# A change to a kernel

A Trainium2 kernel in raw Bass. Each change is traced through the code before it is run; then its result is given, and at the end why.

## The inputs

From the reference program:

~~~python
D_MODEL = 1024
BATCH = 1
SEQ = 256
DEPTH = 2
CHUNK = 64
N_A_LAYERS = DEPTH // 2
N_B_LAYERS = DEPTH - N_A_LAYERS
MIX_WIDTH = D_MODEL
MEM_TOKENS = 256
MEM_HEADS = 4
MEM_WIDTH = D_MODEL // 4
MEM_HEAD_DIM = MEM_WIDTH // MEM_HEADS
A_WIDTH = MIX_WIDTH - MEM_WIDTH
A_HEADS = 4
A_HEAD_DIM = A_WIDTH // A_HEADS
A_CONV = 4
B_HEAD_DIM = 64
B_HEADS = A_WIDTH // B_HEAD_DIM
B_WIDTH = B_HEADS * B_HEAD_DIM
BAND_CHUNKS = 9
BAND = BAND_CHUNKS * CHUNK
KV_PAD = BAND - CHUNK
MAX_REL = 128
REL_SIZE = MAX_REL + CHUNK
D_FF = ((8 * D_MODEL // 3 + 127) // 128) * 128
FFN_CONV = 3
A_IN = 4 * A_WIDTH + 2 * A_HEADS + MEM_WIDTH
B_IN = B_WIDTH + MEM_WIDTH
EPS = 1e-6
GRID_W = 64
CTX_LEN = 256
NA_HEADS = 8
NA_HEAD_DIM = 64
NA_WIDTH = NA_HEADS * NA_HEAD_DIM
NA_KH = 8
NA_KW = 16
HG_HEADS = 4
HG_KEY_DIM = 128
HG_VAL_DIM = 128
HG_KEY = HG_HEADS * HG_KEY_DIM
HG_VAL = HG_HEADS * HG_VAL_DIM
HG_CHUNK = 32
D_FF_2 = 2816
CONV_W = 3
N_EVEN = (DEPTH + 1) // 2
N_ODD = DEPTH // 2
def setup_inputs(seed=0):
    out = dict(first_inputs(seed))
    for name, value in second_inputs(seed + 1).items():
        if name != "x":
            out[name + "_2"] = value
    return out
def setup_inputs(seed=0):
    import zlib
    import numpy as np
    out = dict(_drawn_inputs(seed))
    spreads = {}
    factors = {'a_conv_b': 6.293,
     'ffn_conv_b': 3.687,
     'norm_mix_w_2': 4.556,
     'norm_ffn_w_2': 5.873,
     'na_rpb_2': 8.0,
     'hg_lb_logits_2': 8.0,
     'hg_norm_w_2': 8.0,
     'od_conv_b_2': 64.0,
     'ffn_conv_b_2': 8.0,
     'final_norm_w_2': 8.228}
    for name, (base, spread) in spreads.items():
        noise = np.random.default_rng([zlib.crc32(name.encode()), seed]).standard_normal(out[name].shape)
        drawn = base * np.exp(spread * noise) if base else spread * noise
        out[name] = __import__('jax').numpy.asarray(drawn.astype(out[name].dtype))
    for name, factor in factors.items():
        out[name] = (out[name] * factor).astype(out[name].dtype)
    return out
~~~

## The kernel

This version passes the check below. Parts that the changes do not touch are left out, as marked.

~~~python
import concourse.bass as bass
from concourse import mybir
from contextlib import ExitStack
FP = mybir.dt.float32
FR = mybir.dt.float32r
U32 = mybir.dt.uint32
ACT = mybir.ActivationFunctionType
ALU = mybir.AluOpType
AXX = mybir.AxisListType.X
P = 128
D = 1024
KB = D // P
T = 256
EPS = 1e-6
FF = 2816
NI = FF // 256
RING = 3
# ... lines 18 to 20 left out
HGH = 4
CH = 32
NCH = T // CH
STREAM = [
# ... lines 25 to 28 left out
    ("ada_b", 16, "ada", None), ("b_out", 4, "fm", "mix"), ("ffn1", 3 * NI, "ffn", "lat"),
    ("e_ff", 2, "fm2", "both"), ("e_fb", 2, "fm2", "both"), ("e_hi", 2, "tm2", "both"),
    ("e_hq", 2, "fm", "lat"), ("e_hg", 2, "fm", "lat"), ("ada_h", 24, "ada", None),
    ("e_nq", 2, "fm", "lat"), ("e_nk", 2, "fm2", "both"), ("e_nv", 2, "tm2", "both"),
# ... lines 33 to 35 left out
class Job:
    def __init__(self, unit, kind, half, src, number, banked):
        self.unit, self.kind, self.half, self.src = unit, kind, half, src
        self.number, self.banked = number, banked
def plan():
    jobs, unit, number, banked, last, ada, seen = {}, 0, 0, 0, [], {}, 0
    for name, units, kind, src in STREAM:
        out = []
        if kind == "ada":
            ada[name] = seen
            seen += units
        for u in range(units):
            for half in range(2 if kind.endswith("2") else 1):
                fills = kind != "ada" and not (kind == "ffn" and ffn_kind(u) == "down")
                out.append(Job(unit + u, kind, half, src, number, banked if fills else None))
                number += 1
                banked += fills
            last.append(number)
        jobs[name] = out
        unit += units
    return jobs, unit, last, ada
def ffn_kind(u):
    if u < 2:
# ... lines 59 to 65 stand in the diff
               ("fin_w2", 8), ("a_conv", 60), ("a_head", 6), ("ffn_conv", 4 * NI * 8), ("od_conv", 32),
               ("ada_b", 96), ("hg_lb", 16), ("hg_w", 4), ("cc", 16), ("gate_b", 8)]:
    VECS[_n] = (_at, _w)
    _at += _w
# ... lines 70 to 76 stand in the diff
HCONS = {"m_f": (0, T), "m_b": (T, T), "scan_f": (512, 512), "scan_b": (1024, 512)}
def build(nc, io, out):
    JN = JOBS
    with ExitStack() as ctx:
        def sb(name, shape, dt=FP):
            return ctx.enter_context(nc.sbuf_tensor(name, shape, dt))
        def sem(name):
            return ctx.enter_context(nc.semaphore(name))
        raw = [sb(f"raw{i}", [P, 2048]) for i in range(RING)]
        whi = [sb(f"whi{i}", [P, 2048], FR) for i in range(RING)]
        wlo = [sb(f"wlo{i}", [P, 2048], FR) for i in range(RING)]
        x = sb("x", [P, KB, T])
        t = sb("t", [P, KB, T])
        h_hi = sb("h_hi", [P, KB, 512], FR)
        h_lo = sb("h_lo", [P, KB, 512], FR)
        mix_hi = sb("mix_hi", [P, KB, T], FR)
        mix_lo = sb("mix_lo", [P, KB, T], FR)
        hd_hi = sb("hd_hi", [P, 2, T], FR)
        hd_lo = sb("hd_lo", [P, 2, T], FR)
        vec = sb("vec", [P, NVEC])
        con = sb("con", [P, NCON])
        ones = sb("ones", [P, T])
        gw = sb("gw", [P, KB, 8])
        lb = sb("lb", [P, 4, 2, HGH])
        rs = sb("rs", [P, T])
# ... lines 102 to 107 stand in the diff
        arena = sb("arena", [P, arena_floats])
        def area(at, *shape):
            n = 1
            for s in shape:
                n *= s
            assert at + n <= arena_floats, (at, n)
            a = arena[:, at:at + n]
            if len(shape) == 1:
                return a
            if len(shape) == 2:
                return a.rearrange("p (a b) -> p a b", b=shape[1])
            return a.rearrange("p (a b c) -> p a b c", b=shape[1], c=shape[2])
        def idle(at, *shape):
            a = t[:].rearrange("p k n -> p (k n)")[:, at:at + (shape[0] * shape[1] if len(shape) > 1 else shape[0])]
# ... lines 122 to 126 left out
        small = [sb(f"small{i}", [P, 4]) for i in range(3)]
        s_dec = [sb(f"s_dec{i}", [P, NCH]) for i in range(2)]
# ... lines 129 to 160 left out
        hg = area(7168, HGH, T)
# ... lines 162 to 179 left out
        def vc(name, c=0, n=1):
            at = VECS[name][0] + c
            return vec[:, at:at + n]
        def cn(name):
            if name in HCONS:
                return idle(*HCONS[name])
            at, w = CONS[name]
            return con[:, at:at + w]
        def psum(name):
            return ctx.enter_context(nc.psum_tensor(name, [P, 512], FP))
        L = [psum("L0"), psum("L1")]
        Dn = [psum(f"D{i}") for i in range(4)]
# ... lines 192 to 197 stand in the diff
                        t=bufs[1], q=q[pr:pr + 64, h // 2, qb * P:qb * P + P], k=k(slice(pr, pr + 64), h // 2, w))
        def memory_tiles(layer, q):
            return [tile(h, qb, q, lambda p, c, w: mkv[p, layer, 0, c * T:c * T + w], T,
                         [mkv[:, layer, 1, kb * 256 + h * 64:kb * 256 + h * 64 + 64] for kb in range(2)],
# ... lines 202 to 213 left out
        raw_full = [sem(f"raw_full{i}") for i in range(RING)]
        unit_hi, unit_lo = sem("unit_hi"), sem("unit_lo")
        job_done, job_evac = sem("job_done"), sem("job_evac")
# ... lines 217 to 223 stand in the diff
            "ml_post", "ml_rv", "ml_rs", "ml_h", "mix_hi_done", "mix_lo_done", "ffn_act", "hdh_done", "hdl_done", "down_done",
            "at_sc", "at_max", "at_exp", "at_nrm", "at_tp", "at_pt", "at_o", "bias_ready", "hgf_sig", "hgq_silu",
            "lb_in", "lb_exp", "hg_fg", "hg_g", "hg_b", "hg_bd", "hg_e", "hg_kd", "hg_att", "hg_kdt",
            "hg_am", "hg_u", "hg_st", "hg_o", "hg_sq", "hg_ss", "hg_rv", "hg_rs", "hg_h", "od_h")}
        MIX = {"ml": 2, "memA": 4, "B": 12, "hg": 16, "na": 20, "od": 24}
# ... lines 229 to 232 left out
        def evacuated(name):
            j = JOBS[name][0]
            return j.banked
        def finished(name):
            return JOBS[name][-1].number + 1
        block = ctx.enter_context(nc.Block())
        @block.sync
        def _(sp):
            for v in range(RING):
                sp.dma_start(raw[v][:], io["units"][v]).then_inc(raw_full[v], 16)
            whole = NU // RING
            with sp.Fori(1, whole) as g:
                for r in range(RING):
                    sp.wait_ge(unit_lo, RING * g + (r + 1 - RING))
                    sp.dma_start(raw[r][:], io["units"][bass.ds(RING * g + r, 1)].rearrange("a p n -> (a p) n")) \
                        .then_inc(raw_full[r], 16)
            for v in range(whole * RING, NU):
                sp.wait_ge(unit_lo, v - RING + 1)
                sp.dma_start(raw[v % RING][:], io["units"][v]).then_inc(raw_full[v % RING], 16)
            for k in range(KB):
                sp.wait_ge(R["t_done"], KB * N_FINAL + k + 1)
# ... lines 254 to 256 left out
        def _(gp):
# ... lines 258 to 265 left out
            nc.gpsimd.memset(ones[:], 1.0).then_inc(R["ones_set"], 1)
            gp.wait_ge(ld["con"], 16)
            for h in range(MH):
                gp.wait_ge(R["ml_e"], h + 1)
                for c in (0, T):
                    nc.gpsimd.tensor_tensor(m_e[:, c:c + P], m_e[:, c:c + P], cn("causal"), ALU.mult) \
                        .then_inc(R["ml_mask"], 1)
                for j in JOBS["ada_a"][2 * h:2 * h + 2]:
                    lo(j)
            gp.wait_ge(R["rs_done"], 3)
# ... lines 276 to 281 left out
            for j in JOBS["ada_b"]:
# ... lines 283 to 287 left out
            for j in JOBS["ada_h"]:
# ... lines 289 to 292 left out
                    gp.dma_start(nbias[64 - 64 * half:128 - 64 * half, 6 * h:6 * h + 6, :],
                                 windows(io["nax"][h, 1 - half, 0:64], [[1, 64], [127, 6], [1, 64]])) \
                        .then_inc(ld["nbias"], 16)
# ... lines 296 to 309 stand in the diff
                for n, j in enumerate(JOBS[name]):
                    upto(j.unit + 2)
                    if after:
                        act.wait_ge(job_evac, j.banked + 1)
                        after(n, j)
            def square(src, i):
                A.activation(sq[:, 2 * i:2 * i + 2, :], src[:, 2 * i:2 * i + 2, :], ACT.Square) \
                    .then_inc(R["sq_done"], 1)
            def root():
                stats[0] += 1
                act.wait_ge(R["rv_done"], stats[0])
                A.activation(rs[:], var[:], ACT.Sqrt).then_inc(R["rs_done"], 1)
# ... lines 322 to 326 left out
            def apply(shift=None, col=0, before=None):
                base = KB * applied[0]
                applied[0] += 1
                if before:
                    act.wait_ge(job_done, before)
                for k in range(KB):
                    act.wait_ge(R["t_done"], base + k + 1)
                    dst = h_hi[:, k, col:col + T]
                    if shift is None:
                        A.activation(dst, t[:, k, :], ACT.Copy).then_inc(R["h_hi_done"], 1)
                    else:
                        A.activation(dst, t[:, k, :], ACT.Identity, bias=shift(k)).then_inc(R["h_hi_done"], 1)
            def ffn_parts(n):
                return lambda i: (R["x_ready"], 4 * n + i + 1)
            def attention(tl, t0, g0, ahead=False):
                n = len(tl)
                for i in range(n + 5):
                    if i < n:
# ... lines 345 to 348 left out
                        A.activation(a["p"][g % 3][:, 0:a["w"]], SB_[g % 3][:, 0:a["w"]], ACT.Exp,
                                     bias=small[g % 3][:, 0:1], accum_out=small[g % 3][:, 1:2]) \
                            .then_inc(R["at_exp"], 1)
                    if 0 <= i - 2 < n:
# ... lines 353 to 356 left out
                        A.activation(a["t"][g % 2][:, 0:a["w"]], PT_[g % 2][:, 0:a["w"]], ACT.Copy) \
                            .then_inc(R["at_pt"], 1)
                    if i >= 4 and (i - 4) % 4 == 3:
                        gg = (i - 4) // 4
                        act.wait_ge(R["at_o"], t0 + i - 3)
# ... lines 362 to 367 stand in the diff
                def wh(r, i):
                    s = (u0 + r) % RING
                    act.wait_ge(raw_full[s], i * 16 + 16 * ((u0 + r) // RING + 1))
                    act.wait_ge(job_done, i * 3 + (j0 + r - RING + 1))
                    A.activation(whi[s][:], raw[s][:], ACT.Copy).then_inc(unit_hi, 1)
                def gate(i):
                    act.wait_ge(job_evac, i * 2 + (b0 + 1))
                    A.activation(f_s, f_y, func).then_inc(R["ffn_act"], 1)
                def hidden(i, down):
                    act.wait_ge(job_evac, i * 2 + (b0 + 2))
                    if down is not None:
                        act.wait_ge(job_done, down)
                    A.activation(hd_hi[:], f_h, ACT.Copy).then_inc(R["hdh_done"], 1)
                upto(u0 + 2)
                gate(0)
                upto(u0 + 3)
                hidden(0, None)
                upto(u0 + 4)
                gate(1)
                upto(u0 + 5)
                upto(u0 + 6)
# ... lines 389 to 395 left out
                made[0] = u0 + 3 * (NI - 1) + 1
                i = NI - 1
                upto(u0 + 3 * i + 1)
# ... lines 399 to 408 left out
            A.activation(h_hi[:, :, T:512], t[:], ACT.Copy).then_inc(R["ctx_hi"], 1)
# ... lines 410 to 414 left out
            A.activation(sc[:].rearrange("p k n -> p (k n)"), vc("cc", 0, 16), ACT.Silu).then_inc(R["cc_ready"], 1)
            act.wait_ge(R["cc_ready"], 1)
            A.activation(sc_hl[:, :, 0:2], sc[:], ACT.Copy).then_inc(R["sc_hi"], 1)
# ... lines 418 to 423 left out
            def q_silu(n, j):
                dst = (aq if n < 3 else ak)[:, 2 * (n % 3):2 * (n % 3) + 2, :]
                A.activation(dst, m_y[n % 2], ACT.Silu).then_inc(R["q_silu"], 1)
            def o_sig(n, j):
                dst = ao[:, 2 * n:2 * n + 2, :]
                A.activation(dst, dst, ACT.Sigmoid).then_inc(R["o_sig"], 1)
            jobs("a_qk", q_silu)
            act.wait_ge(R["gate_in"], 1)
            A.activation(g_row[0:4, 2, :], g_row[0:4, 2, :], ACT.Exp).then_inc(R["gate_e"], 1)
            act.wait_ge(R["gate_e"], 1)
            A.activation(g_row[0:4, 2, :], g_row[0:4, 2, :], ACT.Ln, bias=1.0).then_inc(R["gate_l"], 1)
            jobs("a_v")
            act.wait_ge(R["row_ready"], 1)
            A.activation(g_row[0:4, 5, :], g_row[0:4, 5, :], ACT.Exp, scale=-1.0).then_inc(R["em_exp"], 1)
            jobs("a_o", o_sig)
            jobs("a_qm")
            for h in range(MH + 1):
                if h < MH:
# ... lines 442 to 444 left out
                    A.activation(m_e, m_arg, ACT.Exp).then_inc(R["ml_e"], 1)
                if h:
                    _, _, pr = pieces(h - 1)
                    act.wait_ge(R["ml_num"], h)
                    if h > 1:
                        act.wait_ge(R["ml_ss"], h - 1)
                    A.activation(m_sq[:, 0, :], Dn[2][:, 0:T], ACT.Square).then_inc(R["ml_sq"], 1)
# ... lines 452 to 457 stand in the diff
                act.wait_ge(R["ml_h"], 4 * i + 4)
                A.activation(mix_hi[:, 3 * i:3 * i + 3, :], m_hm[:, 3 * i:3 * i + 3, :], ACT.Copy) \
                    .then_inc(R["mix_hi_done"], 1)
# ... lines 461 to 466 left out
            apply(before=finished("ffn0"))
            jobs("kv_k")
            jobs("kv_v")
            apply(before=finished("kv_v"))
# ... lines 471 to 478 left out
            applied[0] += 1
            stat(ctxx, lambda i: (ld["ctx"], 16))
            act.wait_ge(R["mod_ready"], 1)
            apply(lambda k: mod[:, 0, k, 1:2], T)
            stat(x, lambda i: (R["t_done"], KB * 5 + 2 * i + 2))
            apply(lambda k: mod[:, 0, k, 0:1])
            def f_sig(d):
                def run(n, j):
                    A.activation(hf[d][:, n, :], hf[d][:, n, :], ACT.Sigmoid).then_inc(R["hgf_sig"], 1)
                return run
            def hq_silu(dst):
                def run(n, j):
                    A.activation(dst[:, 2 * n:2 * n + 2, :], dst[:, 2 * n:2 * n + 2, :], ACT.Silu) \
# ... lines 492 to 499 left out
            A.activation(lb[:, 0:2], lb[:, 0:2], ACT.Exp).then_inc(R["lb_exp"], 1)
            ada0 = JOBS["ada_h"][0].unit
            for e in range(2 * HGH + 2):
                s = e % 2
                if e < 2 * HGH:
                    act.wait_ge(R["hg_fg"], e + 1)
                    A.activation(s_b[s], s_fg[s], ACT.Ln).then_inc(R["hg_g"], 1)
                if 0 < e <= 2 * HGH:
                    act.wait_ge(R["hg_att"], e)
                    A.activation(s_kt.rearrange("p a b -> p (a b)"), Dn[1][:], ACT.Copy).then_inc(R["hg_kdt"], 1)
                if 0 < e < 2 * HGH:
                    upto(ada0 + 3 * e)
                if e < 2 * HGH:
                    act.wait_ge(R["hg_b"], e + 1)
                    if e > 1:
                        act.wait_ge(R["hg_o"], e - 1)
                    A.activation(s_q[s], s_b[s][:, 0:T], ACT.Exp).then_inc(R["hg_e"], 1)
                    A.activation(s_k[s], s_b[s][:, 0:T], ACT.Exp, scale=-1.0).then_inc(R["hg_e"], 1)
                    ends = s_b[s][:, CH - 1:T:CH] if s == 0 else s_b[s][:, 0:T:CH]
                    A.activation(s_dec[s][:], ends, ACT.Exp).then_inc(R["hg_e"], 1)
                    act.wait_ge(R["hg_bd"], e + 1)
                    A.activation(s_bd[s], s_bd[s], ACT.Exp).then_inc(R["hg_e"], 1)
                    if e:
                        upto(ada0 + 3 * e + 1)
                if e >= 2 and e % 2 == 0:
                    h = e // 2 - 1
                    act.wait_ge(R["hg_o"], e)
                    A.activation(hf[0][:, h, 0:T], L[h % 2][:, 0:T], ACT.Square).then_inc(R["hg_sq"], 1)
                if e >= 3 and e % 2 == 1:
                    h = (e - 3) // 2
                    act.wait_ge(R["hg_rv"], h + 1)
                    A.activation(rs[:], var[:], ACT.Sqrt).then_inc(R["hg_rs"], 1)
                    act.wait_ge(R["hg_h"], h + 1)
                    A.activation(mix_hi[:, 4 + h, :], hf[0][:, h, T:512], ACT.Copy).then_inc(R["mix_hi_done"], 1)
# ... lines 534 to 539 stand in the diff
            attention(T_N, len(T_A) + len(T_B), 10)
            jobs("e_out", lambda n, j: square(x, n))
            root()
            apply(lambda k: mod[:, 0, 24 + k, 0:1])
# ... lines 544 to 546 left out
            apply(lambda k: mod[:, 1, k, 0:1])
            jobs("o_b")
            def o_round(n, j):
                if n % 2:
                    act.wait_ge(R["od_h"], n // 2 + 1)
                    A.activation(mix_hi[:, n - 1:n + 1, :], ocv, ACT.Copy).then_inc(R["mix_hi_done"], 1)
# ... lines 553 to 555 left out
            apply(lambda k: mod[:, 1, 24 + k, 0:1])
# ... lines 557 to 559 left out
        def _(dve):
            V = nc.vector
            steps, made, stats, applied, rounded = [0], [0], [0], [0], [0]
            def step(ins):
                ins.then_inc(dve_step, 1)
                steps[0] = steps[0] + 1
            def sync():
                dve.wait_ge(dve_step, steps[0])
            def lo(v):
                dve.wait_ge(unit_hi, v + 1)
                V.tensor_tensor(wlo[v % RING][:], raw[v % RING][:], whi[v % RING][:].bitcast(FP), ALU.subtract) \
                    .then_inc(unit_lo, 1)
            def upto(v):
                while made[0] <= min(v, NU - 1) and made[0] not in ADA_UNITS:
                    lo(made[0])
                    made[0] += 1
            def past_ada(name):
                assert made[0] == JOBS[name][0].unit
                made[0] = JOBS[name][-1].unit + 1
                dve.wait_ge(unit_lo, made[0])
# ... lines 580 to 582 left out
            def jobs(name, evac, after={}):
                for n, j in enumerate(JOBS[name]):
                    upto(j.unit + 2)
                    dve.wait_ge(job_done, j.number + 1)
# ... lines 587 to 591 left out
            def stat(dim=D):
                dve.wait_ge(R["ss_done"], stats[0] + 1)
# ... lines 594 to 596 left out
                V.reciprocal(var[:], var[:]).then_inc(R["rv_done"], 1)
            def apply(g, src=None, dst=None, shift=None, col=0, before=None, to_h=True):
                src = x if src is None else src
                dst = t if dst is None else dst
                dve.wait_ge(R["rs_done"], stats[0])
                if before:
                    dve.wait_ge(job_done, before)
                for k in range(KB + 1):
                    if k < KB:
                        V.scalar_tensor_tensor(dst[:, k, :], src[:, k, :], g(k), rs[:], ALU.mult, ALU.mult) \
                            .then_inc(R["t_done"], 1)
                    if to_h and k:
                        q = k - 1
                        dve.wait_ge(R["h_hi_done"], rounded[0] + q + 1)
# ... lines 611 to 664 left out
            def ffn(name, f, offsets, gate=None):
                j0, u0, b0 = JOBS[name][0].number, JOBS[name][0].unit, JOBS[name][0].banked
                at = VECS["ffn_conv"][0] + 8 * NI * f
                g_bank, u_bank = L[b0 % 2], L[(b0 + 1) % 2]
                def wl(r, i):
                    s = (u0 + r) % RING
                    dve.wait_ge(unit_hi, i * 3 + (u0 + r + 1))
                    V.tensor_tensor(wlo[s][:], raw[s][:], whi[s][:].bitcast(FP), ALU.subtract).then_inc(unit_lo, 1)
# ... lines 673 to 677 left out
                def convolve(i, g_job):
                    dve.wait_ge(job_done, g_job + 1)
                    conv(f_y, pair(g_bank[:]), [tap(i, n) for n in range(3)], tap(i, 3), offsets) \
                        .then_inc(job_evac, 1)
                def multiply(i, u_job):
                    dve.wait_ge(job_done, u_job + 1)
# ... lines 684 to 718 left out
                for n in range(4):
                    if n < 3:
                        dve.wait_ge(R["down_done"], 3 * f + n + 1)
                    else:
                        dve.wait_ge(job_done, finished(name))
                    if gate is None:
                        dst = x[:, 2 * n:2 * n + 2, :]
                        V.tensor_tensor(dst, dst, pair(Dn[n][:]), ALU.add).then_inc(R["x_ready"], 1)
# ... lines 727 to 736 left out
            dve.wait_ge(R["ctx_hi"], 1)
            V.tensor_tensor(h_lo[:, :, T:512], t[:], h_hi[:, :, T:512].bitcast(FP), ALU.subtract) \
                .then_inc(R["ctx_lo"], 1)
            upto(1)
            dve.wait_ge(R["sc_hi"], 1)
            V.tensor_tensor(sc_hl[:, :, 2:4], sc[:], sc_hl[:, :, 0:2].bitcast(FP), ALU.subtract) \
                .then_inc(R["sc_lo"], 1)
# ... lines 744 to 751 left out
            def qk_conv(n, j, b):
                if n >= 2:
                    dve.wait_ge(R["q_silu"], n - 1)
                at = VECS["a_conv"][0] + 10 * n
# ... lines 756 to 852 left out
            attention(T_A, 0, 0, MIX["ml"], "ada_a")
# ... lines 854 to 858 left out
            apply(lambda k: vc("kv_g", k), before=finished("ffn0"))
            jobs("kv_k", lambda n, j, b: V.tensor_copy(bk[:, 2 * n:2 * n + 2, :], pair(b[:])))
            jobs("kv_v", lambda n, j, b: V.tensor_copy(bv[:, :, 256 * n:256 * n + 256], pair(b[:])))
            apply(lambda k: vc("mix_g", KB + k), before=finished("kv_v"))
# ... lines 863 to 867 left out
            attention(T_B, len(T_A), 2, MIX["memA"], "ada_b")
            residual("b_out")
            stat()
# ... lines 871 to 882 stand in the diff
                                                 vc(name, at, KB), ALU.add, ALU.mult)
                    if n == len(gains) - 1:
                        ins.then_inc(R["mod_ready"], 1)
                    else:
                        step(ins)
                dve.wait_ge(R["mod_ready"], layer + 1)
# ... lines 889 to 892 left out
            apply(lambda k: gain[:, 0, k:k + 1], src=ctxx, shift=lambda k: mod[:, 0, k, 1:2], col=T)
            stat()
            dve.wait_ge(R["h_lo_done"], rounded[0])
            apply(lambda k: gain[:, 1, k:k + 1], shift=lambda k: mod[:, 0, k, 0:1])
# ... lines 897 to 908 left out
            step(V.tensor_tensor(lb[:, 3], lb[:, 0], lb[:, 1], ALU.add))
# ... lines 910 to 919 left out
            dve.wait_ge(R["hgf_sig"], 2 * HGH)
# ... lines 921 to 928 left out
            def forget(e):
                h, d = e // 2, e % 2
                V.tensor_scalar(s_fg[d], hf[d][:, h, :], lb[:, 3, d, h:h + 1], lb[:, 2, d, h:h + 1],
                                ALU.mult, ALU.add).then_inc(R["hg_fg"], 1)
# ... lines 933 to 1015 left out
            V.tensor_tensor(nbias, nbias, cn("na").unsqueeze(1).to_broadcast([P, 48, 64]), ALU.add) \
# ... lines 1017 to 1029 left out
            def short_conv(n):
                dve.wait_ge(job_evac, JOBS["o_cu"][2 * n + 1].banked + 1)
                at = VECS["od_conv"][0] + 8 * n
                if n:
                    dve.wait_ge(R["mix_lo_done"], MIX["na"] + n)
# ... lines 1035 to 1038 left out
                dve.wait_ge(R["mix_hi_done"], MIX["na"] + n + 1)
                V.tensor_tensor(mix_lo[:, 2 * n:2 * n + 2, :], ocv, mix_hi[:, 2 * n:2 * n + 2, :].bitcast(FP),
                                ALU.subtract).then_inc(R["mix_lo_done"], 1)
            for n, j in enumerate(JOBS["o_cu"]):
                upto(j.unit + 2)
                dve.wait_ge(job_done, j.number + 1)
# ... lines 1045 to 1055 left out
        def _(pe):
            mm = nc.tensor.matmul
            stats, h_in = [0], [0]
# ... lines 1059 to 1062 left out
            def job(j, first=False, h_base=None):
                s = j.unit % RING
                w = [r[s][:].rearrange("p (k n) -> p k n", n=256) for r in (whi, wlo)]
                rows = (mix_hi, mix_lo) if j.src == "mix" else (h_hi, h_lo)
                c0, cw = {"lat": (0, T), "mix": (0, T), "ctx": (T, T), "both": (0, 512)}[j.src]
                pe.wait_ge(unit_lo, j.unit + 1)
# ... lines 1069 to 1071 left out
                for part in range(1 if j.kind == "fm2" else 2):
                    for k in range(KB):
                        if first and part == 0 and h_base is not None:
# ... lines 1075 to 1083 left out
                        else:
                            dst = b[:, part * 256:part * 256 + 256]
                            at = (c0 if j.kind == "tm" else j.half * T) + part * P
                            W = [q[:, k, at:at + P] for q in rows]
                            H = [q[:, k, :] for q in w]
                        ins = mm3(dst, W, H, k == 0, k == KB - 1)
                ins.then_inc(job_done, 1)
            def jobs(name, fresh=False, after={}):
                for n, j in enumerate(JOBS[name]):
                    job(j, n == 0, h_in[0] if fresh else None)
                    if n == 0 and fresh:
# ... lines 1095 to 1110 stand in the diff
                for k in (2 * i, 2 * i + 1):
                    ins = mm(N0[:, 0:T], ones[:, 0:P], sq[:, k, :], start=k == 0, stop=k == KB - 1)
                if i == 3:
                    ins.then_inc(R["ss_done"], 1)
                    stats[0] += 1
# ... lines 1116 to 1122 left out
            def attention(tl, t0, g0, mixbase, ada=None):
                n = len(tl)
                for i in range(n + 3):
                    if i < n:
# ... lines 1127 to 1130 left out
                        ins = mm(b[:, 0:a["w"]], a["q"], a["k"], start=True, stop=a["bias"] is None)
                        if a["bias"] is not None:
                            ins = mm(b[:, 0:a["nb"]], cn("flip"), a["bias"], start=False, stop=True)
                        ins.then_inc(R["at_sc"], 1)
                    if 0 <= i - 2 < n:
# ... lines 1136 to 1139 left out
                        for kb in range(a["w"] // P):
                            ins = nc.tensor.transpose(PT_[g % 2][:, kb * P:kb * P + P],
                                                      a["p"][g % 3][:, kb * P:kb * P + P], ident)
                        ins.then_inc(R["at_tp"], 1)
                    if i >= 3:
# ... lines 1145 to 1150 left out
                        dst = OB[(g0 + gg) % 2][pr:pr + 64, c:c + P]
                        for kb, v in enumerate(a["v"]):
                            ins = mm(dst, v, a["t"][g % 2][:, kb * P:kb * P + P], start=kb == 0,
                                     stop=kb == len(a["v"]) - 1)
# ... lines 1155 to 1160 stand in the diff
                def chunk(r, i, which):
                    s = (u0 + r) % RING
                    pe.wait_ge(unit_lo, i * 3 + (u0 + r + 1))
                    pe.wait_ge(job_evac, i * 2 + (b0 + which - 1))
                    b = L[(b0 + which) % 2]
                    w = [q[s][:].rearrange("p (k n) -> p k n", n=256) for q in (whi, wlo)]
# ... lines 1167 to 1170 left out
                    ins.then_inc(job_done, 1)
                def down(r, i, first=False):
                    s = (u0 + r) % RING
                    pe.wait_ge(unit_lo, i * 3 + (u0 + r + 1))
                    pe.wait_ge(R["hdl_done"], i + f * NI)
                    w = [q[s][:].rearrange("p (k n) -> p k n", n=D) for q in (whi, wlo)]
# ... lines 1177 to 1182 left out
                    ins.then_inc(job_done, 1)
                def last_down():
                    s = (u0 + 3 * NI - 1) % RING
                    pe.wait_ge(unit_lo, u0 + 3 * NI)
                    pe.wait_ge(R["hdl_done"], NI * (f + 1))
                    w = [q[s][:].rearrange("p (k n) -> p k n", n=D) for q in (whi, wlo)]
# ... lines 1189 to 1195 left out
                    ins.then_inc(job_done, 1)
# ... lines 1197 to 1211 left out
            pe.wait_ge(R["ctx_lo"], 1)
            jobs("mk0")
            pe.wait_ge(R["ones_set"], 1)
# ... lines 1215 to 1241 left out
            def scores(h):
# ... lines 1243 to 1245 left out
                mm(Dn[1][:, 0:T], sel, g_row[0:4, 4, :], start=True, stop=True)
                mm(Dn[1][:, T:512], sel, g_row[0:4, 5, :], start=True, stop=True)
                for sb_, (c, w) in enumerate(((0, T), (T, P))):
                    q0 = T - w
                    mm(Dn[0][:, c:c + w], ak[:, full, sb_ * P:sb_ * P + P], aq[:, full, q0:T],
                       start=True, stop=False)
                    ins = mm(Dn[0][:, c:c + w], ak[hp, half, sb_ * P:sb_ * P + P], aq[hp, half, q0:T],
                             start=False, stop=True)
                ins.then_inc(R["ml_s"], 1)
            def weighted(dst, lhs):
                mm(dst, lhs(0), m_p[:, 0:T], start=True, stop=False)
                return mm(dst[:, P:T], lhs(1), m_p[:, T:T + P], start=False, stop=True)
            pe.wait_ge(R["em_ready"], 1)
            pe.wait_ge(R["q_silu"], 6)
            pe.wait_ge(R["sc_lo"], 1)
            scores(0)
            for h in range(MH):
# ... lines 1263 to 1266 left out
                    scores(h + 1)
                if h:
                    pe.wait_ge(R["ml_post"], h)
# ... lines 1270 to 1280 stand in the diff
            pe.wait_ge(R["mix_lo_done"], MIX["memA"])
            residual("a_out")
            ffn("ffn0", 0)
# ... lines 1284 to 1289 left out
            attention(T_B, len(T_A), 2, MIX["memA"], "ada_b")
# ... lines 1291 to 1303 left out
            def head_sums(h):
                pe.wait_ge(R["hg_sq"], h + 1)
                mm(N0[:, 0:T], ones[:, 0:P], hf[0][:, h, 0:T], start=True, stop=True).then_inc(R["hg_ss"], 1)
            for e in range(2 * HGH):
                h, d = e // 2, e % 2
                pe.wait_ge(R["hg_kd"], e + 1)
                for tb in range(2):
                    mm(Dn[0][:, tb * P:tb * P + P], s_k[d][:, tb * P:tb * P + P], s_q[d][:, tb * P:tb * P + P],
                       start=True, stop=True)
                for b in range(4):
                    ins = nc.tensor.transpose(Dn[1][:, b * P:b * P + P], s_bd[d][:, b * P:b * P + P], ident)
                ins.then_inc(R["hg_att"], 1)
                modulate("ada_h", 3 * e)
# ... lines 1317 to 1319 left out
                for tb in range(2):
                    mm(Dn[1][:, 0:P], s_kt[:, 2 + tb, :], hv[:, 2 + tb, h * P:h * P + P], start=tb == 0,
                       stop=tb == 1)
                for tb in range(2):
                    ins = mm(Dn[2 + tb][:], s_kt[:, tb, :], s_vb[:, tb, :], start=True, stop=True)
                ins.then_inc(R["hg_u"], 1)
                modulate("ada_h", 3 * e + 1)
# ... lines 1327 to 1330 left out
                for tb in range(2):
                    mm(L[h % 2][:, tb * P:tb * P + P], hv[:, tb, h * P:h * P + P], s_am[d][:, tb * P:tb * P + P],
                       start=d == 0 and tb == 0, stop=False, skip_group_check=True)
                for c in range(NCH):
                    ins = mm(L[h % 2][:, c * CH:c * CH + CH], s_st[:, c, :], s_q[d][:, c * CH:c * CH + CH],
                             start=False, stop=d == 1 and c == NCH - 1, skip_group_check=True)
# ... lines 1337 to 1342 stand in the diff
            jobs("e_nv")
            pe.wait_ge(job_evac, evacuated("e_out"))
            pe.wait_ge(R["bias_ready"], 3)
            attention(T_N, len(T_A) + len(T_B), 10, MIX["hg"])
            pe.wait_ge(R["mix_lo_done"], MIX["na"])
# ... lines 1348 to 1354 left out
def kernel(**inputs):
    import numpy as np
    import concourse.bacc as bacc
    from concourse.bass_utils import run_bass_kernel_spmd as run
    a = {k: np.asarray(v) for k, v in inputs.items()}
    def rows(m):
        return np.ascontiguousarray(m.T.reshape(KB, P, -1).transpose(1, 0, 2))
    def cols(v):
        v = v.reshape(v.shape[:-1] + (-1, P))
        return np.moveaxis(v, -1, 0)
# ... lines 1365 to 1378 left out
    ada = [units(a["ada_w_2"][l]) for l in range(2)]
# ... lines 1380 to 1391 left out
    def taps(w, b, order):
        return np.concatenate([cols(w[list(order)]).transpose(0, 2, 1), cols(b)[:, :, None]], axis=2)
# ... lines 1394 to 1396 left out
    parts = {
# ... lines 1398 to 1402 left out
        "ffn_conv": np.stack(ffn_taps, 1),
        "od_conv": taps(a["od_conv_w_2"][0], a["od_conv_b_2"][0], CENTRED),
        "ada_b": cols(a["ada_b_2"]), "hg_lb": cols(a["hg_lb_logits_2"]), "hg_w": cols(a["hg_norm_w_2"][0]),
        "cc": cols(np.stack([a["c_2"][0], a["c_ctx_2"]])).transpose(0, 2, 1),
        "gate_b": np.broadcast_to(a["a_gate_b"][0], (P, 8)),
    }
    vecs = np.concatenate([parts[n].reshape(P, -1) for n in VECS], axis=1)
    i = np.arange(P)
    q, k = i[:, None], i[None, :]
    same = (q // CH) == (k // CH)
    f32 = np.float32
    scan_f, scan_b = np.ones((P, 512), f32), np.ones((P, 512), f32)
# ... lines 1415 to 1419 left out
    start = np.clip(c - 8, 0, 48)[:, None]
    cc = np.arange(64)[None, :]
    consts = {
# ... lines 1423 to 1428 stand in the diff
    hcons = np.concatenate([consts[n] for n in HCONS], axis=1)
    relx = np.pad(a["b_rel_bias"][0][:, ::-1], ((0, 0), (127, 193)), mode="edge")
    nax = np.pad(a["na_rpb_2"][0][:, 4:11, :], ((0, 0), (0, 0), (48, 48)))
    arrays = {
        "x": rows(a["x"][0]), "mem": rows(a["mem"][0]), "ctx": rows(a["ctx_2"][0]),
        "vecs": vecs, "cons": cons, "gate": wa[:, 3072:3080].reshape(KB, P, 8).transpose(1, 0, 2),
        "units": np.concatenate(stream), "hcons": hcons, "relx": relx, "nax": nax,
# ... lines 1436 to 1438 left out
    for n in arrays:
        arrays[n] = np.ascontiguousarray(arrays[n])
# ... lines 1441 to 1446 left out
~~~

## The check

Each version is built for the chip and then run in the instruction-level simulator with its race detector on. The run must end, and the outputs must be finite and agree with the reference within bounds. A version can fail by a data race, a semaphore race, a deadlock, NaN or inf, wrong values, a read of memory that it has not written, or a refusal by the build. The simulator fills memory that was never written with NaN and refuses most reads of bytes that still belong to an earlier tile.

## Change 1, to the kernel above

~~~diff
--- before.py
+++ after.py
@@ -59,7 +59,8 @@
         return ("g", "u")[u]
     return ("g", "u", "down")[(u - 2) % 3] if u < 3 * NI - 1 else "down"
 JOBS, NU, LAST, ADA = plan()
-ADA_UNITS = {j.unit for n in ADA for j in JOBS[n]}
+MODS = [j for n in ADA for j in JOBS[n]]
+ADA_UNITS = {j.unit for j in MODS}
 VECS = {}
 _at = 0
 for _n, _w in [("mix_g", 16), ("ffn_g", 16), ("kv_g", 8), ("fin_g", 8), ("mix_w2", 16), ("ffn_w2", 16),
@@ -70,7 +71,7 @@
 NVEC = _at
 CONS = {}
 _at = 0
-for _n, _w in [("ident", 128), ("flip", 128), ("causal", 128), ("row4", 4), ("na", 64)]:
+for _n, _w in [("ident", 128), ("flip", 128), ("causal", 128), ("row4", 4), ("fold", 2), ("na", 64)]:
     CONS[_n] = (_at, _w)
     _at += _w
 NCON = _at
@@ -102,6 +103,7 @@
         var = sb("var", [P, T])
         sc = sb("sc", [P, KB, 2])
         sc_hl = sb("sc_hl", [P, KB, 4], FR)
+        ada_row = sb("ada_row", [4, T])
         mod = sb("mod", [P, 2, 48, 2])
         gain = sb("gain", [P, 5, KB])
         arena_floats = 14976
@@ -192,6 +194,8 @@
         M0 = psum("M0")
         N0 = psum("N0")
         ident = cn("ident")
+        m_rows = M0[0:4, T:512]
+        m_cols = M0[:, 0:192].rearrange("p (a b) -> p a b", b=2)
         def tile(h, qb, q, k, w, v, mix, bufs, bias=None, nb=0):
             pr = (h % 2) * 64
             return dict(w=w, pr=pr, qb=qb, mix=mix + h // 2, bias=bias, nb=nb, v=v, p=bufs[0],
@@ -217,7 +221,7 @@
         out_done = sem("out_done")
         dve_step, act_step = sem("dve_step"), sem("act_step")
         R = {n: sem(n) for n in (
-            "ones_set", "cc_ready", "sc_hi", "sc_lo", "ctx_hi", "ctx_lo", "sq_done", "ss_done", "rv_done", "rs_done", "t_done",
+            "ones_set", "cc_ready", "sc_hi", "sc_lo", "ada_out", "ada_turned", "ctx_hi", "ctx_lo", "sq_done", "ss_done", "rv_done", "rs_done", "t_done",
             "h_hi_done", "h_lo_done", "x_ready", "mod_ready", "q_silu", "o_sig",
             "gate_tm", "gate_sum", "gate_T", "gate_in", "gate_e", "gate_l", "row_ready", "em_exp", "em_ready",
             "acol_T", "acol_ready", "ml_s", "ml_arg", "ml_e", "ml_mask", "ml_p", "ml_num", "ml_sq", "ml_ss",
@@ -296,14 +300,20 @@
         @block.scalar
         def _(act):
             A = nc.scalar
-            made, stats, applied, rounded = [0], [0], [0], [0]
+            made, stats, applied, copied = [0], [0], [0], [0]
             def hi(v):
                 act.wait_ge(raw_full[v % RING], 16 * (v // RING + 1))
                 if v >= RING:
                     act.wait_ge(job_done, LAST[v - RING])
                 A.activation(whi[v % RING][:], raw[v % RING][:], ACT.Copy).then_inc(unit_hi, 1)
+            def rows_out():
+                act.wait_ge(job_done, MODS[copied[0]].number + 1)
+                A.activation(ada_row[:], m_rows, ACT.Copy).then_inc(R["ada_out"], 1)
+                copied[0] += 1
             def upto(v):
                 while made[0] <= min(v, NU - 1):
+                    if made[0] - RING in ADA_UNITS and made[0] - RING == MODS[min(copied[0], len(MODS) - 1)].unit:
+                        rows_out()
                     hi(made[0])
                     made[0] += 1
             def jobs(name, after=None):
@@ -362,6 +372,7 @@
                         A.activation(mix_hi[:, tl[i - 4]["mix"], :], OB[(g0 + gg) % 2][:, 0:T], ACT.Copy) \
                             .then_inc(R["mix_hi_done"], 1)
                     if ahead and i < n and i % 2:
+                        rows_out()
                         upto(made[0])
             def ffn(name, f, func):
                 j0, u0, b0 = JOBS[name][0].number, JOBS[name][0].unit, JOBS[name][0].banked
@@ -452,6 +463,7 @@
                     A.activation(m_sq[pr:pr + 64, 1, :], Dn[2][pr:pr + 64, T:512], ACT.Square) \
                         .then_inc(R["ml_sq"], 1)
                 upto(JOBS["ada_a"][0].unit + 2 * h + 1)
+            rows_out()
             act.wait_ge(R["ml_rv"], MH)
             A.activation(m_v, m_v, ACT.Sqrt).then_inc(R["ml_rs"], 1)
             for i in range(2):
@@ -534,6 +546,7 @@
                 if e < 2 * HGH:
                     upto(ada0 + 3 * e + 2)
             upto(made[0] + 1)
+            rows_out()
             jobs("e_nq")
             jobs("e_nk")
             jobs("e_nv")
@@ -871,12 +884,9 @@
             apply(lambda k: vc("ffn_g", KB + k))
             ffn("ffn1", 1, CAUSAL3)
             def modulation(layer, gains):
-                dve.wait_ge(job_done, finished(("ada_b", "ada_h")[layer]))
+                dve.wait_ge(R["ada_turned"], 24 * (layer + 1))
                 bias = vc("ada_b", 48 * layer, 48).unsqueeze(2).to_broadcast([P, 48, 2])
-                both = M0[:, 192 * layer:192 * layer + 192].rearrange("p (a b) -> p a b", b=4)
-                step(V.tensor_tensor(mod[:, layer, :, :], both[:, :, 0:2], bias, ALU.add))
-                sync()
-                step(V.tensor_tensor(mod[:, layer, :, :], both[:, :, 2:4], mod[:, layer, :, :], ALU.add))
+                step(V.tensor_tensor(mod[:, layer, :, :], m_cols[:, 48 * layer:48 * layer + 48, :], bias, ALU.add))
                 sync()
                 for n, (slot, blk, c, name, at) in enumerate(gains):
                     ins = V.scalar_tensor_tensor(gain[:, slot, :], mod[:, layer, blk:blk + KB, c], 1.0,
@@ -1095,16 +1105,21 @@
                         h_in[0] += KB
                     if n in after:
                         after[n]()
+            def turn(n):
+                pe.wait_ge(R["ada_out"], n + 1)
+                for c in range(2):
+                    ins = mm(m_cols[:, 2 * n + c, :], ada_row[:, c * P:c * P + P], cn("fold")[0:4], start=True,
+                             stop=True)
+                ins.then_inc(R["ada_turned"], 1)
             def modulate(name, u):
                 v, n = JOBS[name][u].unit, ADA[name] + u
+                if u:
+                    turn(n - 1)
                 pe.wait_ge(unit_lo, v + 1)
-                for c in range(2):
-                    at = 4 * (2 * n + c)
-                    for k in range(KB):
-                        for q in (whi, wlo):
-                            w = q[v % RING][:, k * 256 + c * P:k * 256 + c * P + P]
-                            ins = mm(M0[:, at:at + 4], w, sc_hl[:, k, :], start=k == 0 and q is whi,
-                                     stop=k == KB - 1 and q is wlo, skip_group_check=True)
+                for k in range(KB):
+                    for q in (whi, wlo):
+                        ins = mm(m_rows, sc_hl[:, k, :], q[v % RING][:, k * 256:k * 256 + 256],
+                                 start=k == 0 and q is whi, stop=k == KB - 1 and q is wlo)
                 ins.then_inc(job_done, 1)
             def sums(i):
                 pe.wait_ge(R["sq_done"], 4 * stats[0] + i + 1)
@@ -1155,6 +1170,8 @@
                         ins.then_inc(R["at_o"], 1)
                     if ada and i < n and i % 2 == 0:
                         modulate(ada, i // 2)
+                if ada:
+                    turn(23)
             def ffn(name, f):
                 jl = JOBS[name]
                 j0, u0, b0 = jl[0].number, jl[0].unit, jl[0].banked
@@ -1270,11 +1287,12 @@
                 weighted(Dn[2][:, 0:T], lambda s: av[:, s, full * P:full * P + P])
                 weighted(Dn[2][hp, T:512], lambda s: av[:, s, half * P + pr:half * P + pr + 64])
                 weighted(Dn[3][:, 0:T], lambda s: ones[:, 0:P]).then_inc(R["ml_num"], 1)
-                modulate("ada_a", 2 * h)
                 pe.wait_ge(R["ml_sq"], 2 * h + 2)
                 mm(N0[:, 0:T], ones[:, 0:P], m_sq[:, 0, :], start=True, stop=False)
                 mm(N0[:, 0:T], ones[hp, 0:P], m_sq[hp, 1, :], start=False, stop=True).then_inc(R["ml_ss"], 1)
+                modulate("ada_a", 2 * h)
                 modulate("ada_a", 2 * h + 1)
+            turn(7)
             pe.wait_ge(R["mix_lo_done"], MIX["ml"])
             pe.wait_ge(job_evac, evacuated("a_out"))
             attention(T_A, 0, 0, MIX["ml"])
@@ -1337,6 +1355,7 @@
                 ins.then_inc(R["hg_o"], 1)
                 modulate("ada_h", 3 * e + 2)
             head_sums(HGH - 1)
+            turn(47)
             pe.wait_ge(R["mix_lo_done"], MIX["hg"])
             jobs("e_nq")
             jobs("e_nk")
@@ -1423,6 +1442,7 @@
         "ident": np.eye(P, dtype=f32), "flip": np.eye(P, dtype=f32)[::-1], "causal": (q <= k).astype(f32),
         "m_f": np.tile((same & (q <= k)).astype(f32), (1, 2)), "m_b": np.tile((same & (q >= k)).astype(f32), (1, 2)),
         "scan_f": scan_f, "scan_b": scan_b, "row4": (i[:, None] // CH == np.arange(4)[None]).astype(f32),
+        "fold": (np.minimum(i, 4)[:, None] % 2 == np.arange(2)[None]).astype(f32) * (i[:, None] < 4),
         "na": np.where((cc >= start) & (cc < start + 16), 0, NEG).astype(f32)[::-1],
     }
     cons = np.concatenate([consts[n] for n in CONS], axis=1)
~~~

### Trace

1. The hunks, in diff order.
 - `MODS` lists the 48 ada jobs (8 + 16 + 24).
 - `CONS` gains `fold`, 2 columns.
 - New SBUF `ada_row` [4, 256], 1 KiB per partition.
 - New PSUM views `m_rows = M0[0:4, T:512]` and `m_cols = M0[:, 0:192]`.
 - New semaphores `ada_out` and `ada_turned`.
 - ACT: `rows_out` is added, called in `upto`, in attention with `ahead`, after the mixer head loop, and after the e loop.
 - DVE: `modulation` waits on `ada_turned` and does one add.
 - PE: `turn` is added and `modulate` is rewritten. `turn(23)`, `turn(7)` and `turn(47)` are explicit, and `modulate("ada_a", 2 * h)` moves behind the `ml_ss` sums.
 - The host builds the `fold` array.

2. Are the operands legal? `modulate` uses `sc_hl[:, k, :]` (128 × 4) as stationary and 256 weight columns as moving, giving 4 partitions × 256 fp32, or 1 KiB inside one bank. `turn` contracts over 4 partitions: stationary `ada_row` 4 × 128, moving `fold[0:4]` 4 × 2, output 128 × 2. ACT may read PSUM. Both shapes are legal. `fold` rows 0..3 are [1,0], [0,1], [1,0], [0,1], so rows 0 and 2 (hi and lo of one vector) add up, as do 1 and 3. That agrees with `sc_hl` holding hi in 0:2 and lo in 2:4.

3. Does `start=True` in `turn` spoil an open sum? The Trainium skill's PSUM page says a `first_mm` matmul clears written bits, not data, over the bank × the quadrants written. Each `modulate` runs its 16 matmuls without a `turn` between them, and `turn` is a single matmul per output. Older `m_cols` keep their data. This closes.

4. Can ACT read M0 while PE writes it? `rows_out` waits `MODS[copied[0]].number + 1`. PE's next printed M0 write is `turn(n)`, which waits `R["ada_out"], n + 1`. The pair also protects `ada_row`: copy n+1 waits for `modulate` n+1, which the in-order PE issues and completes after `turn(n)`. Closed.

5. ada_a counts, first unit a. `jobs("a_qm")` leaves `made` at a+2. ACT h=0 adds nothing. At h=1, `upto(a+3)` copies row 0 at made = a+3. At h=2 it copies 1 and 2, at h=3 it copies 3 and 4, at h=4 it copies 5 and 6. The explicit call copies 7. PE h=0 needs row 0 for its second `modulate`; ACT reaches that copy after `ml_sq`, which PE does not hold up, because it issues `ml_num` 1 first. PE h=3 needs rows 5 and 6, which ACT h=4 copies after its squares; these need `ml_num` 4, already issued. No cycle.

6. ada_b: `modulate(ada, i // 2)` at even i gives 16 units over i = 0..30, and ACT copies at odd i = 1..31. PE at i=2 needs row 8, copied by ACT at i=1 after PE's i=0. The last copy makes `ada_out` 24, so `turn(23)` and `ada_turned` 24 close.

7. ada_h, first unit u, eight e iterations on PE, ten on ACT. `jobs` before the loop can leave `made` at u+2, and e=0's `upto(ada0 + 2)` makes it u+3. At ACT e=1, `upto(ada0 + 3)` copies unit 0 when made = u+3, `upto(ada0 + 4)` copies unit 1, `upto(ada0 + 5)` copies unit 2. In general ACT e copies units 3e−3, 3e−2, 3e−1. PE e=0 needs unit 0 copied before `modulate("ada_h", 1)`; ACT e=1 copies it straight after `hg_kdt`. No cycle for these first trips. A middle trip, PE e=3, needs unit 8 for `modulate` 9; ACT e=3 copies it behind `hg_rv` 1 and `hg_h` 1. The call site of `head_sums(0)` and the DVE code are left out, so that trip is not settled by printed lines.

8. The last trip, PE e=7. Its `modulate` 21 needs unit 20, which ACT e=7 copies through `upto(ada0 + 23)`. Next comes `modulate("ada_h", 3 * e + 1)` = 22, after `hg_u`. It calls `turn` on unit 21, global index 45, and waits `ada_out` 46. Which ACT line copies unit 21? It needs `made` = u+24. The three `upto` calls are guarded by `0 < e < 2 * HGH` or `e < 2 * HGH`, so they stop at e=7 with `made` = u+24 afterwards and `copied` = 45. The next caller is `upto(made[0] + 1)`, after the loop.

9. Before that, ACT passes e=8. It waits `hg_att` 8 and copies `s_kt`, which lets PE reach `hg_u`. Then `e >= 2 and e % 2 == 0` holds and it runs `act.wait_ge(R["hg_o"], e)` with e = 8. PE raises `hg_o` once per iteration, the eighth time at the end of e=7, behind `modulate` 22. So PE waits for `ada_out` 46, which ACT issues only after the loop, and ACT waits for `hg_o` 8, which PE issues only after that `turn`. Could another instruction raise either? `ada_out` comes only from `rows_out`, and the ACT loop is printed whole. Could `made` have run further ahead? The cap at `ada0 + 23` limits it to u+24 by e=8, since it starts from the u+2 of step 7. Before the change, `modulate` waited only on `unit_lo`, so the ring was open. The cycle stands.

10. `modulation(1)` waits `ada_turned` 48, and the DVE read of `m_cols` follows `turn(47)`; both are never reached. No earlier fault was found in M0's ordering, in the values or in the operands, and nothing in this stall depends on timing. The forecast is a hang in the forget-gate loop at e=7 on PE against e=8 on ACT.

Verdict before the run: it deadlocks (chance of passing: 4 in 100).

### Result

The version was refused by the build.

~~~text
AssertionError: ran out of SBUF while allocating tensor arena (dt.float32[128, 14976]); need 59904B, have 59328B (base=170016, top=229344)
  line 1463, in kernel: build(nc, io, out)
  line 110, in build: arena = sb("arena", [P, arena_floats])
  line 83, in sb: return ctx.enter_context(nc.sbuf_tensor(name, shape, dt))
~~~

## Trying a fix

The message counts bytes per partition: `arena` needs 14976 × 4 = 59904, and 229344 − 170016 = 59328 remain, 576 short. The change's `ada_row` takes 256 × 4 = 1024 although it has 4 partitions; without it 448 would be spare. The row can take existing space, idle through all three ada phases. `hd_hi` serves the printed FFNs only, and those lie between the phases, so it fits better than `rs` or `var`. Two faults wait behind this. Steps 8 and 9 hold: ACT e=8 must copy ada_h row 21 before waiting for `hg_o` 8, and row 22 must be copied before e=9 waits for `hg_rv` 4. Also, after the last `rows_out`, `copied` is 48; at made = u+26 the `min` clamp matches `MODS[47]` again, and `rows_out` would index `MODS[48]`.

~~~diff
--- before.py
+++ after.py
@@ -104,5 +104,5 @@
         sc = sb("sc", [P, KB, 2])
         sc_hl = sb("sc_hl", [P, KB, 4], FR)
-        ada_row = sb("ada_row", [4, T])
+        ada_row = hd_hi[0:4, 0, :].bitcast(FP)
         mod = sb("mod", [P, 2, 48, 2])
         gain = sb("gain", [P, 5, KB])
@@ -313,5 +313,5 @@
             def upto(v):
                 while made[0] <= min(v, NU - 1):
-                    if made[0] - RING in ADA_UNITS and made[0] - RING == MODS[min(copied[0], len(MODS) - 1)].unit:
+                    if copied[0] < len(MODS) and made[0] - RING == MODS[copied[0]].unit:
                         rows_out()
                     hi(made[0])
@@ -522,4 +522,7 @@
                 if 0 < e < 2 * HGH:
                     upto(ada0 + 3 * e)
+                if e == 2 * HGH:
+                    rows_out()
+                    rows_out()
                 if e < 2 * HGH:
                     act.wait_ge(R["hg_b"], e + 1)
~~~

The arena gets 60352 bytes against 59904. At e=8 the copies of rows 21 and 22 let PE reach `hg_o` 8 and `modulate` 23; the call after the loop copies row 23, and the bound stops a 49th. The reuse of `hd_hi` is ordered through `job_done` and `job_evac`. Risks are a left-out use of `hd_hi`, the place of `head_sums(0)` that step 7 left open, and a build rule on its float32 view. A pass is more likely than not. Chance of passing: 70 in 100.

The patched version was refused by the build.

~~~text
DOES NOT COMPILE: [INTERNAL_ERROR] [NCC_INLA001] Unhandled exception with message: === BIR verification failed ===
Reason: Instruction output is consumed by FP32r matmult I-5869 but is not rounded to FP32r
Instruction: I-443
Opcode: Activation
Instruction Source: (Activation: I-443)Source Kernel "kernel:"File "kernel.py",line 311
Output index: 0
Argument AP:
Access Pattern: [[512,4],[1,256]]
Offset: 0
Memory Location: {hd_hi}@SB<0,155776>(128x2048)#Internal DebugInfo: <hd_hi||[128, 2, 256]>
[cut]
~~~

### A second try, on top of the first

The run shows that the space fault is gone and the build traced the whole kernel, but the patch fell short: the alias was barred. I-443 is the ACT copy at `kernel.py` line 311, writing 4 partitions × 256 float32 elements at offset 0 of `hd_hi`. Matmult I-5869, likely one of the FFN's, reads those bytes as FP32r, so this copy must round; the rest is cut. Rounding would drop bits of the row, so it needs memory that no FP32r matmul reads. Before `modulation(0)`, `mod`, `gain` and `lb` are idle in the printed code: 192 + 40 + 32 = 264 floats. In the ada_h loop `mod` is live, but `mix_g`, `ffn_g`, `kv_g`, `a_conv`, `a_head` and two of the four `ffn_conv` parts are spent: 16 + 16 + 8 + 60 + 6 + 176 = 282.

~~~diff
--- before.py
+++ after.py
@@ -64,6 +64,6 @@
 VECS = {}
 _at = 0
-for _n, _w in [("mix_g", 16), ("ffn_g", 16), ("kv_g", 8), ("fin_g", 8), ("mix_w2", 16), ("ffn_w2", 16),
-               ("fin_w2", 8), ("a_conv", 60), ("a_head", 6), ("ffn_conv", 4 * NI * 8), ("od_conv", 32),
+for _n, _w in [("fin_g", 8), ("mix_w2", 16), ("ffn_w2", 16), ("fin_w2", 8), ("mix_g", 16), ("ffn_g", 16),
+               ("kv_g", 8), ("a_conv", 60), ("a_head", 6), ("ffn_conv", 4 * NI * 8), ("od_conv", 32),
                ("ada_b", 96), ("hg_lb", 16), ("hg_w", 4), ("cc", 16), ("gate_b", 8)]:
     VECS[_n] = (_at, _w)
@@ -99,12 +99,14 @@
         ones = sb("ones", [P, T])
         gw = sb("gw", [P, KB, 8])
-        lb = sb("lb", [P, 4, 2, HGH])
+        late = sb("late", [P, 264])
+        lb = late[:, 232:264].rearrange("p (a b c) -> p a b c", b=2, c=HGH)
         rs = sb("rs", [P, T])
         var = sb("var", [P, T])
         sc = sb("sc", [P, KB, 2])
         sc_hl = sb("sc_hl", [P, KB, 4], FR)
-        ada_row = hd_hi[0:4, 0, :].bitcast(FP)
-        mod = sb("mod", [P, 2, 48, 2])
-        gain = sb("gain", [P, 5, KB])
+        mod = late[:, 0:192].rearrange("p (a b c) -> p a b c", b=48, c=2)
+        gain = late[:, 192:232].rearrange("p (a b) -> p a b", b=KB)
+        spent = VECS["mix_g"][0]
+        ada_rows = (late[0:4, 0:T], vec[0:4, spent:spent + T])
         arena_floats = 14976
         arena = sb("arena", [P, arena_floats])
@@ -309,5 +311,5 @@
             def rows_out():
                 act.wait_ge(job_done, MODS[copied[0]].number + 1)
-                A.activation(ada_row[:], m_rows, ACT.Copy).then_inc(R["ada_out"], 1)
+                A.activation(ada_rows[copied[0] // 24], m_rows, ACT.Copy).then_inc(R["ada_out"], 1)
                 copied[0] += 1
             def upto(v):
@@ -1112,5 +1114,5 @@
                 pe.wait_ge(R["ada_out"], n + 1)
                 for c in range(2):
-                    ins = mm(m_cols[:, 2 * n + c, :], ada_row[:, c * P:c * P + P], cn("fold")[0:4], start=True,
+                    ins = mm(m_cols[:, 2 * n + c, :], ada_rows[n // 24][:, c * P:c * P + P], cn("fold")[0:4], start=True,
                              stop=True)
                 ins.then_inc(R["ada_turned"], 1)
~~~

Both rows are now float32 bytes that no printed FP32r matmul reads. `late` takes 1056 bytes, just what the three tensors took, so the space total holds. Rows 0 to 23 end before `modulation(0)`, which waits for `ada_turned` 24; later rows fall on spent vectors. The host packs by `VECS` order, so the reordering carries through. Left-out code could still fill `lb` early or read a spent vector, and the middle trips of step 7 stay untested. Chance of passing: 72 in 100.

The patched version passed the check.

The pass confirms the patched version as a whole under the check; it was not run on a chip. The shortage is cured, and the row-at-a-time turning through `fold` stays. No run tested the two `rows_out` calls at e=8 or the `len(MODS)` bound alone, so those faults rest on the trace and the code. Placing rows over `lb` and the spent vectors guessed at left-out lines; the pass bears it out only for the check.

## Why change 1 failed

A tile's partition count does not lower its cost: the allocator reserves its free size on all 128 partitions. The Trainium skill's SBUF page gives 224 KiB less 16 KiB of DMA scratch. Before the change the same arena fitted because no separate row buffer stood before it; the two `fold` columns add 8 B and are not the cause.

The refused first try adds a rule: an activation that writes memory which an FP32r matmul reads must round to FP32r. In this refusal, use at another time did not excuse the unrounded write. The message does not show whether the build compares whole tensors or only the overlapping bytes. `late` and `vec` meet it.

The ring of steps 8 and 9 is a second fault by the code: a queue runs in order, so ACT has to issue a copy that PE needs before it waits for what PE raises after it. Before the change `modulate` waited for no row copy. Change 1's index past `MODS` is a third fault by the code; the build was refused before that line was reached, and try 1 already bounds the index.

On a chip. The build refuses this version, so no program exists and nothing reaches a chip.

The trace in hindsight. No step added up SBUF. Step 1 noted "1 KiB per partition", and step 2 tested shapes, engine access and the values of `fold`, taking for granted that the space existed.

The allocations from `raw` to `gain` are all printed. With `vec` at 678 floats and `con` at 454, they come to 153488 B including `ada_row`. `arena` makes 213392 B, above the usable space of about 208 KiB, before `small` and `s_dec` are counted. Without `ada_row` the sum is 212368 B.

Steps 8 and 9 hold by the printed lines, though no run showed their cycle. The patched version does not have it, because ACT copies rows 21 and 22 before its wait for the eighth `hg_o`. Step 7 left the middle trips open, and the patched version, which leaves them as they were, ran through them.

Step 10 looked for an earlier fault only in M0's ordering, the values and the operands. It passed over allocation and over the `min` clamp in `upto`, which matches the last ada unit again once all 48 rows are copied. The forecast of a hang was false: both of those stop the build before any queue order matters.

To carry over. When a change adds an SBUF tensor to a kernel with one large arena, sum the printed allocations in bytes per partition, counting a four-partition tensor at its full free size. Do this before tracing semaphores, since allocation is refused first. If the data moves into existing memory, check the type that its other readers use as well as when it is idle.
